# A change to a kernel

A Trainium2 kernel in raw Bass. Each change is traced through the code before it is run; then its result is given, and at the end why.

## The inputs

From the reference program:

~~~python
D_MODEL = 1024
BATCH = 1
SEQ = 256
DEPTH = 2
EPS = 1e-6
A_GROUPS = 4
A_GROUP_DIM = 128
A_CHUNK = 128
A_WIDTH = A_GROUPS * A_GROUP_DIM
B_WINDOWS = (2, 4, 8, 16)
B_GROUPS = 4
B_GROUP_DIM = 128
B_WIDTH = B_GROUPS * B_GROUP_DIM
C_HEADS = 8
C_HEAD = 64
C_WIDTH = C_HEADS * C_HEAD
C_DECAY_LORA = 64
C_AAA_LORA = 64
C_GATE_LORA = 128
C_LORA = C_DECAY_LORA + C_AAA_LORA + C_GATE_LORA
C_PROJ = 3 * C_WIDTH + C_LORA
C_GN_EPS = 64e-5
D_HEADS = 8
D_HEAD = 64
D_WIDTH = D_HEADS * D_HEAD
D_GROUPS = 2
D_STATE = 128
D_CONV = 4
D_CHUNK = 128
D_CONV_DIM = D_WIDTH + 2 * D_GROUPS * D_STATE
N_BRANCH = 4
BRANCH_WIDTH = 512
IN_SPLITS = (2 * A_WIDTH, B_WIDTH, C_PROJ, D_WIDTH, D_CONV_DIM, D_HEADS, N_BRANCH * D_MODEL)
IN_DIM = sum(IN_SPLITS)
D_FF = 3584
N_EXPERTS = 8
TOP_K = 2
N_DENSE = (DEPTH + 1) // 2
N_MOE = DEPTH // 2
kernel_name = 'hybrid_gated_4mixer_moe_trunk'
F32 = jnp.float32
~~~

The reference program's inputs, by name, type and shape:

~~~text
x: float32 [1, 256, 1024]
norm_mix_g: float32 [2, 1024]
w_in: float32 [2, 1024, 8968]
a_ln_g: float32 [2, 512]
a_ln_b: float32 [2, 512]
a_w_s: float32 [2, 4, 128, 128]
a_b_s: float32 [2, 4, 128]
b_w_pool: float32 [2, 4, 128, 128]
b_scale: float32 [2, 512]
c_mix: float32 [2, 1792]
c_w0: float32 [2, 512]
c_w2: float32 [2, 64, 512]
c_a0: float32 [2, 512]
c_a2: float32 [2, 64, 512]
c_g2: float32 [2, 128, 512]
c_k_k: float32 [2, 512]
c_k_a: float32 [2, 512]
c_r_k: float32 [2, 8, 64]
c_ln_g: float32 [2, 512]
c_ln_b: float32 [2, 512]
d_conv_w: float32 [2, 4, 1024]
d_conv_b: float32 [2, 1024]
d_dt_bias: float32 [2, 8]
d_a_log: float32 [2, 8]
d_skip: float32 [2, 8]
d_norm_g: float32 [2, 512]
w_branch: float32 [2, 4, 512, 1024]
w_out: float32 [2, 1024, 1024]
norm_ffn_g: float32 [2, 1024]
ffn_w_gate: float32 [1, 1024, 3584]
ffn_w_up: float32 [1, 1024, 3584]
ffn_w_down: float32 [1, 3584, 1024]
moe_router: float32 [1, 1024, 8]
moe_w_gate: float32 [1, 8, 1024, 3584]
moe_w_up: float32 [1, 8, 1024, 3584]
moe_w_down: float32 [1, 8, 3584, 1024]
norm_final_g: float32 [1024]
~~~

## The kernel

This version passes the check below. Parts that the changes do not touch are left out, as marked.

~~~python
from contextlib import ExitStack
import concourse.bass as bass
from concourse import mybir
F32 = mybir.dt.float32
F32R = mybir.dt.float32r
ALU = mybir.AluOpType
ACT = mybir.ActivationFunctionType
AX_X = mybir.AxisListType.X
P = 128
T = 256
D = 1024
DT = D // P
L = 2
NCH = T // P
FF = 3584
FT = FF // P
E = 8
# ... lines 18 to 21 left out
CAP = 96
BLK = 16
CW = BLK * P
RING = 6
# ... lines 26 to 32 left out
NS = 11
N_SLOTS = 5
# ... lines 35 to 37 left out
N_MERGE = 3 * STEPS
# ... lines 39 to 47 left out
N_LATE = N_MERGE + N_OUT
N_MIX = NZ + N_LATE
N_GU = FT
N_DOWN = DT * FT // BLK
GROUPS = FF // 512
N_FFN = N_GU + N_DOWN
FFN0 = N_MIX
MIX1 = N_MIX + N_FFN
MOE0 = MIX1 + N_MIX
# ... lines 57 to 113 left out
    for stage, bank in uses:
# ... lines 115 to 118 left out
M_PLAN, M_TOTAL = bank_plan(M_USES)
# ... lines 120 to 124 left out
G_PLAN, G_TOTAL = bank_plan(G_USES)
def trunk(nc, x_in, stream, pp_in, cc_in, sw_in, rep_in, out):
    with ExitStack() as ctx:
        def sb(name, shape):
            return ctx.enter_context(nc.sbuf_tensor(name, shape, F32))
        def sem(name):
            return ctx.enter_context(nc.semaphore(name))
# ... lines 132 to 145 left out
        small = sb("small", [P, 256])
        arena_at = -(-nc.sbuf_base // 32) * 32
        arena = sb("arena", [P, 31336])
        def part(name, at, shape):
            return nc.alloc_sbuf_tensor_at(name, [P] + shape, F32R, offset=arena_at + 4 * at)
        ring_low = nc.alloc_sbuf_tensor_at("ring_low", [P, RING, CW], F32R, offset=ring_at)
        gbank = [ctx.enter_context(nc.psum_tensor(f"g{i}", [P, 512], F32)) for i in range(4)]
        mbank = [ctx.enter_context(nc.psum_tensor(f"m{i}", [P, 512], F32)) for i in range(4)]
        def area(at, n):
            return arena[:, at:at + n]
        def tiles(at, n, w=T):
            return area(at, n * w).rearrange("p (n t) -> p n t", n=n)
        def const(name, n=P):
            return cc[:, CC[name]:CC[name] + n]
        def par(l, name, j=0, rows=P):
# ... lines 161 to 165 left out
        ident, ones, heads = const("ident"), const("ones"), const("heads")
# ... lines 167 to 222 left out
        mg_high = part("mg_high", 15976, [DT, T])
# ... lines 224 to 227 left out
        gu = tiles(4096, FT)
        sil = tiles(11264, 7)
        sil2 = area(11264, 1024).rearrange("p (i f) -> p i f", i=2)
        gu_high = part("gu_high", 4096, [FT, T])
        gu_low = part("gu_low", 15976, [FT, T])
        w_high = part("w_high", 23144, [2, CW])
        gu_tmp = area(13056, T)
        crow = tiles(20072, E)
        xg = tiles(18024, DT)
        moe_tmp = area(16000, 512)
# ... lines 238 to 257 stand in the diff
        landed = [sem(f"landed{i}") for i in range(RING)]
        chunks_used = sem("chunks_used")
        g_drained = [sem(f"g_drained{i}") for i in range(4)]
        m_filled = [sem(f"m_filled{i}") for i in range(4)]
# ... lines 262 to 274 left out
        high_ready = sem("high_ready")
        low_ready = sem("low_ready")
# ... lines 277 to 283 left out
        S = {n: sem(n) for n in (
            "conv_done conv_silu dt_raw dt_exp cs_ready seg_ready seg_exp "
            "mt_ready d_endraw d_endexp xde_ready er_ready csc_ready yd_ready ydsq "
            "v_stats v_std vn_ready wm_ready ya_ready pooled zc_mixed lora_ready "
# ... lines 288 to 294 stand in the diff
            eng.wait_ge(m_filled[bank], l * M_TOTAL[bank] + n)
        def m_free(eng, l, stage):
            bank, n = M_PLAN[stage]
            if l * M_TOTAL[bank] + n > 1:
                eng.wait_ge(m_drained[bank], l * M_TOTAL[bank] + n - 1)
        def m_done(eng, l, stage):
            bank, n = M_PLAN[stage]
            eng.wait_ge(m_drained[bank], l * M_TOTAL[bank] + n)
        def g_free(eng, l, unit):
            bank, n = G_PLAN[unit]
            if l * G_TOTAL[bank] + n > 1:
                eng.wait_ge(g_drained[bank], l * G_TOTAL[bank] + n - 1)
        def g_done(eng, l, unit):
            bank, n = G_PLAN[unit]
            eng.wait_ge(g_drained[bank], l * G_TOTAL[bank] + n)
# ... lines 310 to 334 left out
        def half_free(eng, l, m, b):
            at = 2 * (l * N_LATE + m) + b - N_SLOTS
# ... lines 337 to 352 left out
        block = ctx.enter_context(nc.Block())
        @block.sync
        def _(sp):
            first = CC["ident"]
# ... lines 357 to 385 left out
        def _(pe):
            pe.wait_ge(consts_in, 16)
            def mm(o, a, b, start=True, stop=True):
                return pe.matmul(o, a, b, start=start, stop=stop, skip_group_check=True)
            def three(o, high, low, x_high, x_low, start, stop):
                mm(o, high, x_high, start, False)
                mm(o, high, x_low, False, False)
                return mm(o, low, x_high, False, stop)
# ... lines 394 to 416 left out
            def turn(l, stage, parts):
# ... lines 418 to 421 left out
            def project(l, lo, hi):
                for n in range(lo, hi):
                    name, i = Z_UNITS[n]
                    slot = (chunk0(l) + n) % RING
                    split = 1 <= n <= NS
                    if split:
                        pe.wait_ge(low_ready, l * (NS + N_FFN) + n)
                        low = ring_low[:, slot, :].rearrange("p (b m) -> p b m", b=BLK)
                        high = w_high[:, n % 2, :].rearrange("p (b m) -> p b m", b=BLK)
                    else:
                        w = chunk(chunk0(l) + n)
                    if name == "v":
# ... lines 434 to 436 left out
                        wl = ring_low[:, slot, :].rearrange("p (k f) -> p k f", k=4)
                        wh = w_high[:, n % 2, :].rearrange("p (k f) -> p k f", k=4)
# ... lines 439 to 677 left out
            def merge_quarters(l, lo, hi):
                for n in range(lo, hi):
                    (step, unit), part = MERGE_CHUNKS[n // 4], n % 4
                    half, quarter = part // 2, part % 2
                    wh, wl = halves(l, n // 4, half)
# ... lines 683 to 699 left out
            def merge(l):
                merge_quarters(l, SIDE_END, 12 * STEPS)
                for i, b in ((0, 0), (1, 0), (0, 1), (1, 1), (2, 0), (2, 1), (3, 0), (3, 1)):
                    wh, wl = halves(l, N_MERGE + i, b)
                    if b == 0:
                        g_free(pe, l, ("out", i))
                    for j in range(2):
                        for k in range(4):
                            kt = 4 * b + k
# ... lines 709 to 737 left out
            def tokens(i):
                for c in range(NCH):
                    bank, n = G_PLAN[("out", 2 * i + c)]
# ... lines 741 to 752 left out
            def ffn_split():
                low = [ring_low[:, i, :].rearrange("p (b m) -> p b m", b=BLK) for i in range(RING)]
                high = [w_high[:, i, :].rearrange("p (b m) -> p b m", b=BLK) for i in range(2)]
# ... lines 756 to 792 left out
            def expert_chunk(e, n):
                slot = (N_CHUNKS + n) % RING
                pe.wait_ge(landed[slot], e * (16 * N_FFN // RING) + 16 * ((N_CHUNKS + n) // RING + 1))
                return ring[:, slot, :]
            def overflowed(e):
                done = e * (2 * GROUPS + 4) + (FT + 4)
                for n in range(N_GU):
# ... lines 800 to 803 left out
                    for k in range(4):
                        for j in range(4):
                            last = mm(gbank[2 * up + j // 2][:, (j % 2) * T:(j % 2 + 1) * T], w[:, k, j, :], h[:, 4 * half_k + k, :],
                                      half_k == 0 and k == 0 and j % 2 == 0, half_k == 1 and k == 3)
                    last.then_inc(chunks_used, 1)
                pe.wait_ge(ffn_drained, done + 2 * GROUPS)
                for k in range(FT):
                    if k % 2 == 0:
                        w = expert_chunk(e, N_GU + k // 2).rearrange("p (b m) -> p b m", b=BLK)
                    for d in range(DT):
                        last = mm(mbank[d // 2][:, (d % 2) * T:(d % 2 + 1) * T], w[:, (k % 2) * DT + d, :], gu[:, k, :],
# ... lines 815 to 837 stand in the diff
                        k = 2 * i + j
                        o = bank[i % 2][:, j * T:(j + 1) * T]
                        mm(o, ytok_high[:, k * P:(k + 1) * P], back, True, False)
# ... lines 841 to 904 stand in the diff
                pe.wait_ge(S["chosen_ready"], 1)
                mm(mbank[1][:, 16:24], const("incl_up"), chosen[:, 0, :], True, True)
                mm(mbank[1][:, 24:32], ones[:, 0:P], chosen[:, 0, :], False, False)
                mm(mbank[1][:, 24:32], const("incl_up"), chosen[:, 1, :], False, True)
# ... lines 909 to 917 stand in the diff
                    pe.transpose(mbank[0][0:E, c * P:(c + 1) * P], place_tok[:, c, 0:E], ident)
                    last = pe.transpose(mbank[1][0:E, c * P:(c + 1) * P], comb_tok[:, c, 0:E], ident)
                last.then_inc(S["rows_turned"], 1)
# ... lines 921 to 923 left out
                for e in range(E):
                    last = mm(gbank[e // 2][:, (e % 2) * T:(e % 2 + 1) * T], ident[0:E, e:e + 1].to_broadcast([E, P]), routeT[:, 0, :])
# ... lines 926 to 928 left out
            for l in range(L):
# ... lines 930 to 965 left out
        def _(act):
# ... lines 967 to 981 left out
            def evacuate(l, units):
                for unit in units:
                    name, i = unit
                    act.wait_ge(chunks_used, unit_chunk(l, unit) + 1)
                    src = gb(unit)[:, :]
# ... lines 987 to 1149 left out
            def z_high(l, n):
                c = chunk0(l) + n
                act.wait_ge(landed[c % RING], 16 * (c // RING + 1))
                if l and n <= 2:
                    act.wait_ge(chunks_used, chunk0(l))
                A(w_high[:, n % 2, :], ring[:, c % RING, :], ACT.Copy).then_inc(high_ready, 1)
            def split_h(n):
                for i in range(4):
                    act.wait_ge(h_ready, DT * n + 2 * i + 2)
                    A(h_high[:, 2 * i:2 * i + 2, :], h[:, 2 * i:2 * i + 2, :], ACT.Copy).then_inc(S["h_split_high"], 1)
            def high(n):
                slot = (FFN0 + n) % RING
                act.wait_ge(landed[slot], 16 * ((FFN0 + n) // RING + 1))
                A(w_high[:, n % 2, :], ring[:, slot, :], ACT.Copy).then_inc(high_ready, 1)
            def dense():
                for s in range(FT):
                    act.wait_ge(chunks_used, FFN0 + s + 1)
                    if s >= 7:
                        act.wait_ge(ffn_drained, s - 6)
                    A(sil[:, s % 7, :], gbank[s % 4][:, 0:T], ACT.Silu).then_inc(silu_done, 1)
                    high(s + 2)
# ... lines 1171 to 1179 stand in the diff
                    A(ytok_high[:, i * 512:(i + 1) * 512], mbank[2 + i][0:CAP, :], ACT.Copy).then_inc(S["y_ready"], 1)
            def moe_high(n):
                slot = (MOE0 + n) % RING
# ... lines 1183 to 1224 stand in the diff
            def overflowed(e):
                for g in range(GROUPS):
                    act.wait_ge(chunks_used, e * N_FFN + (N_CHUNKS + 4 * g + 2))
                    for i in range(2):
                        A(sil2[:, i, :], gbank[i][:, :], ACT.Silu).then_inc(silu_done, 1)
            for l in range(L):
                norm(lambda i: act.wait_ge(ffn_drained, FT + i + 1) if l else act.wait_ge(x_loaded[i], 16), lambda: filled(act, l, "norm1"),
# ... lines 1232 to 1235 left out
                for n in range(10):
                    act.wait_ge(chunks_used, chunk0(l) + n + 1)
# ... lines 1238 to 1332 left out
        def _(dve):
# ... lines 1334 to 1471 left out
            def mixer_c(l):
# ... lines 1473 to 1478 left out
                q.step(V.tensor_copy(spread.rearrange("p (h m) -> p h m", h=H), along(ident[0:H, 0:H], 64)), S["spread_ready"])
# ... lines 1480 to 1552 left out
                for c in range(NCH):
# ... lines 1554 to 1569 left out
                    for lv in range(LEVELS):
                        z_lows(l, SIDE_AT[f"z{lv}{c}"][1] // 2 + 3)
                        off = cc[:, CC["off"] + lv * P:CC["off"] + (lv + 1) * P]
                        for g in range(2):
                            four = slice(4 * g, 4 * g + 4)
                            filled(dve, l, f"t{g}{lv}{c}")
                            src = mb(f"t{g}{lv}{c}")[:, :].rearrange("p (i t) -> p i t", i=4)
# ... lines 1577 to 1645 left out
            def products(l, lo, hi):
                for n in range(2 * STEPS):
                    step, i = n // 2, n % 2
                    if lo < 4 * MERGE_CHUNKS.index((step, 2)) + 4 <= hi:
# ... lines 1650 to 1662 left out
                        else:
                            dve.wait_ge(merged, 2 * STEPS * l + n)
                            q.add(TT(mg[n % 4], sg_of(step, i).rearrange("p (j t) -> p j t", j=2), mg[n % 4], ALU.add), merged)
                            if i == 1:
                                for p in (n % 4 - 1, n % 4):
                                    dve.wait_ge(S["mg_high_ready"], 4 * l + p + 1)
                                    TT(mg_low[p][:, :, :], mg[p], mg_high[:, 2 * p:2 * p + 2, :], ALU.subtract).then_inc(S["mg_low_ready"], 1)
            def merge(l):
                products(l, SIDE_END, 12 * STEPS)
                z_lows(l, 2 * N_LATE)
                for i in range(N_OUT):
                    unit = ("out", i)
                    dve.wait_ge(chunks_used, unit_chunk(l, unit) + 1)
                    x2 = x[:, 2 * i:2 * i + 2, :]
                    q.add(TT(x2, gb(unit)[:, :].rearrange("p (j t) -> p j t", j=2), x2, ALU.add), g_drained[G_PLAN[unit][0]])
                    if l == 1:
                        g_done(dve, l, unit)
                        for k in (2 * i, 2 * i + 1):
# ... lines 1681 to 1689 stand in the diff
                dve.wait_ge(high_ready, l * (NS + N_FFN) + n)
                slot = (chunk0(l) + n) % RING
                TT(ring_low[:, slot, :], ring[:, slot, :], w_high[:, n % 2, :], ALU.subtract).then_inc(low_ready, 1)
            def split_h(n, i):
                dve.wait_ge(S["h_split_high"], 4 * n + i + 1)
                two = slice(2 * i, 2 * i + 2)
                TT(h_low[i // 2][:, 2 * (i % 2):2 * (i % 2) + 2, :], h[:, two, :], h_high[:, two, :], ALU.subtract).then_inc(S["h_split"], 1)
            def low(n):
                dve.wait_ge(high_ready, NS + n + 1)
                slot = (FFN0 + n) % RING
                TT(ring_low[:, slot, :], ring[:, slot, :], w_high[:, n % 2, :], ALU.subtract).then_inc(low_ready, 1)
            def dense():
                for n in range(FT):
                    low(n + 1)
# ... lines 1704 to 1706 left out
                    TT(gu_tmp, gbank[n % 4][:, T:2 * T], sil[:, n % 7, :], ALU.mult).then_inc(S["gu_part"], 1)
                    dve.wait_ge(S["gu_part"], n * 2 + 1)
                    V.tensor_copy(gu_high[:, n, :], gu_tmp).then_inc(S["gu_part"], 1)
# ... lines 1710 to 1713 left out
                for i in range(4):
                    if i < 3:
                        dve.wait_ge(ffn_pair, i + 1)
                    else:
                        dve.wait_ge(chunks_used, FFN0 + N_FFN)
                    x2 = x[:, 2 * i:2 * i + 2, :]
                    TT(x2, mbank[i][:, :].rearrange("p (j t) -> p j t", j=2), x2, ALU.add).then_inc(ffn_drained, 1)
                dve.wait_ge(ffn_drained, FT + 4)
            def overflowed(e):
                done = e * (2 * GROUPS + 4) + (FT + 4)
                for g in range(GROUPS):
                    dve.wait_ge(chunks_used, e * N_FFN + (N_CHUNKS + 4 * g + 4))
                    for i in range(2):
                        dve.wait_ge(silu_done, e * (2 * GROUPS) + (FT + 2 * g + i + 1))
                        TT(gu[:, 4 * g + 2 * i:4 * g + 2 * i + 2, :], gbank[2 + i][:, :].rearrange("p (j t) -> p j t", j=2),
                           sil2[:, i, :].rearrange("p (j t) -> p j t", j=2), ALU.mult).then_inc(ffn_drained, 1)
                dve.wait_ge(chunks_used, e * N_FFN + (N_CHUNKS + N_FFN))
                m2 = moe_tmp.rearrange("p (j t) -> p j t", j=2)
                for i in range(4):
                    x2 = x[:, 2 * i:2 * i + 2, :]
                    dve.wait_ge(S["b_done"], e * 4 + (i + 1))
# ... lines 1735 to 1806 stand in the diff
                    V.memset(mbank[i][0:CAP, :], 0.0).then_inc(S["zeroed"], 1)
                q.add(V.memset(small[:, 82:118], 0.0), v_seq)
                q.step(V.memset(restart, 1.0))
                q.step(V.memset(restart[:, 0:16:8], 0.0))
                merge(1)
                m_done(dve, 1, "norm2")
                q.step(V.reciprocal(tok_scale, tok_rms), S["scale_ready"])
                dve.wait_ge(m_filled[1], L * M_TOTAL[1] + 1)
                flat2 = lambda i: rt[:, 16 * i:16 * i + 16]
                r3 = lambda i: flat2(i).rearrange("p (c e) -> p c e", c=NCH)
                v1, v2, dd = small[:, 32:34], small[:, 34:36], small[:, 36:38]
                p1, p2_ = small[:, 40:42], small[:, 42:44]
                logits = mbank[1][:, 0:16].rearrange("p (c e) -> p c e", c=NCH)
                def pick(lg, top, first):
                    q.step(V.tensor_reduce(top, lg, AX_X, ALU.max))
                    q.step(TT(r3(4), lg, along(top, E), ALU.is_equal))
                    q.step(V.tensor_tensor_scan(flat2(5), restart, flat2(4), 0.0, ALU.mult, ALU.add))
                    q.step(V.scalar_tensor_tensor(flat2(first), flat2(5), 1.0, flat2(4), ALU.is_equal, ALU.mult))
# ... lines 1825 to 1828 left out
                q.step(TT(dd, v1, v2, ALU.subtract))
                q.step(TT(dd, dd, tok_scale, ALU.mult), S["logits_top"])
                for c in range(NCH):
# ... lines 1832 to 1838 stand in the diff
                for c in range(NCH):
                    htok_lows(1, c)
                dve.wait_ge(S["probs"], 1)
                q.add(TT(r3(4), r3(1), along(p1, E), ALU.mult), v_seq)
                q.step(TT(r3(5), r3(2), along(p2_, E), ALU.mult))
                q.step(TT(comb_tok[:, :, 0:E], r3(4), r3(5), ALU.add), S["comb_ready"])
                V.memset(back.bitcast(F32), 0.0).then_inc(S["back_ready"], 1)
            def htok_lows(i, c):
                dve.wait_ge(S["htok_high_ready"], 2 * i + c + 1)
                two = slice(i * 512, (i + 1) * 512)
                V.scalar_tensor_tensor(htok_low[:, c, two], gbank[2 * i + c][:, :], tok_scale[:, c:c + 1], htok_high[:, c, two],
                                       ALU.mult, ALU.subtract).then_inc(S["htok_low_ready"], 1)
            def again():
                own = Count(dve, S["rows_ready"])
                for c in range(NCH):
                    own.step(V.tensor_scalar(rstd[:, c * P:(c + 1) * P], ident, tok_scale[:, c:c + 1], None, ALU.mult))
# ... lines 1855 to 1903 left out
def kernel(x, norm_mix_g, w_in, a_ln_g, a_ln_b, a_w_s, a_b_s, b_w_pool, b_scale, c_mix, c_w0, c_w2, c_a0, c_a2, c_g2,
# ... lines 1905 to 1940 left out
    for l in range(L):
        put = {"norm_mix": cols(f(norm_mix_g)[l]), "norm_ffn": cols(f(norm_ffn_g)[l]), "mix": cols(f(c_mix)[l]), "w0": cols(f(c_w0)[l]),
# ... lines 1943 to 1952 left out
    for l in range(L):
        put = {"w_s": f(a_w_s)[l].transpose(2, 0, 1).reshape(P, 512), "pool": f(b_w_pool)[l].transpose(1, 0, 2).reshape(P, 512),
# ... lines 1955 to 1966 left out
    put = {"ident": i == j, "ones": np.ones((P, T)), "heads": i // 64 == j // 64, "strict_up": i < j, "incl_up": i <= j,
# ... lines 1968 to 1972 left out
           "slots": np.tile(np.arange(CAP), (P, 1)), "slot": np.arange(P)[:, None]}
# ... lines 1974 to 1988 left out
~~~

## The check

Each version is built for the chip and then run in the instruction-level simulator with its race detector on. The run must end, and the outputs must be finite and agree with the reference within bounds. A version can fail by a data race, a semaphore race, a deadlock, NaN or inf, wrong values, a read of memory that it has not written, or a refusal by the build. The simulator fills memory that was never written with NaN and refuses most reads of bytes that still belong to an earlier tile.

## Change 1, to the kernel above

~~~diff
--- before.py
+++ after.py
@@ -238,20 +238,20 @@
         routeT = area(16512, 1024)[0:E].rearrange("p (i t) -> p i t", i=4)
         rt = area(17536, 256)
         htok_high = part("htok_high", 22120, [NCH, D])
-        htok_low = part("htok_low", 27776, [NCH, D])
-        hg_high = part("hg_high", 24168, [DT, CAP])
-        hg_low = part("hg_low", 27000, [DT, CAP])
-        we_high = [part(f"we_high{i}", at, [CW]) for i, at in enumerate((0, CW, 24936))]
+        htok_low = part("htok_low", 27752, [NCH, D])
+        hg_high = part("hg_high", 26216, [DT, 2 * CAP])
+        hg_low = part("hg_low", 29800, [DT, 2 * CAP])
+        we_high = [part(f"we_high{i}", at, [CW]) for i, at in enumerate((0, CW, 24168))]
         eu_high = part("eu_high", 4096, [FT, CAP])
         eu_low = part("eu_low", 6784, [FT, CAP])
         sil_tok = area(9472, 1024)[0:CAP].rearrange("p (b f) -> p b f", b=2)
         hid_tok = area(10496, 1024)[0:CAP].rearrange("p (b f) -> p b f", b=2)
-        put_r = part("put_r", 13952, [NCH, CAP])
+        put_r = part("put_r", 13312, [NCH, 2 * CAP])
         put = put_r[:, :, :].bitcast(F32)
         back = part("back", 14144, [T])[0:CAP, :]
         ytok_high = part("ytok_high", 14400, [D])[0:CAP, :]
         ytok_low = part("ytok_low", 11520, [D])[0:CAP, :]
-        tok_scale, tok_rms, slot_scale = small[:, 44:46], small[:, 46:48], small[0:CAP, 48:49]
+        tok_scale, tok_rms, slot_scale = small[:, 44:46], small[:, 46:48], small[0:CAP, 48:50]
         restart = small[:, 64:80]
         comb_tok = small[:, 82:100].rearrange("p (c e) -> p c e", c=NCH)
         place_tok = small[:, 100:118].rearrange("p (c e) -> p c e", c=NCH)
@@ -288,7 +288,7 @@
             "cum_ready e_ready kr_ready krsq ss_ready ss_sqrt rk_ready ab_ready x_ready "
             "s0_ready cent osq yc_ready gated b_done logits_top probs comb_ready xg_ready scale_ready chosen_ready htok_high_ready htok_low_ready slot_ready back_turned y_low_out rows_in rows_ready rows_turned crow_filled h_again "
             "out_ready counted htok_done flag_ready put_ready back_ready "
-            "by_head_ready spread_ready sr_ready vr_ready reset_ready y_high_ready y_low_ready mg_high_ready mg_low_ready hg_filled hg_high_ready hg_ready silu_tok hid_ready hid_turned eu_high_ready eu_ready y_ready zeroed back_filled back_drained h_split h_split_high gu_part").split()}
+            "by_head_ready spread_ready sr_ready vr_ready reset_ready y_high_ready y_low_ready mg_high_ready mg_low_ready hg_filled weights_filled hg_high_ready hg_ready silu_tok hid_ready hid_turned eu_high_ready eu_ready y_ready zeroed back_filled back_drained h_split h_split_high gu_part").split()}
         flag = ctx.enter_context(nc.sbuf_tensor("flag", [P, 2], mybir.dt.int32))
         def filled(eng, l, stage):
             bank, n = M_PLAN[stage]
@@ -815,23 +815,31 @@
                                   k == 0 and d % 2 == 0, k == FT - 1)
                     if k % 2:
                         last.then_inc(chunks_used, 1)
-            def gather(e):
-                for src in (htok_high, htok_low):
-                    if src is htok_low:
-                        pe.wait_ge(S["htok_low_ready"], 4)
-                    for i in range(2):
-                        for j in range(4):
-                            for c in range(NCH):
-                                k = 4 * i + j
-                                last = mm(mbank[i][:, j * CAP:(j + 1) * CAP], src[:, c, k * P:(k + 1) * P], put_r[:, c, :],
-                                          src is htok_high and j == 0 and c == 0, src is htok_low and c == 1)
-                        if src is htok_low:
-                            if i:
-                                pe.wait_ge(S["comb_ready"], 1)
-                                for c in range(NCH):
-                                    last = mm(mbank[1][0:CAP, 4 * CAP:4 * CAP + 1], put[:, c, :],
-                                              comb_tok[:, c, e:e + 1] if isinstance(e, int) else comb_tok[:, c, bass.ds(e, 1)], c == 0, c == 1)
-                            last.then_inc(S["hg_filled"], 1)
+            def gather(pair, first=False):
+                def block(src, i, j):
+                    k = 2 * i + j
+                    for c in range(NCH):
+                        last = mm(gbank[i][:, j * 2 * CAP:(j + 1) * 2 * CAP], src[:, c, k * P:(k + 1) * P], put_r[:, c, :],
+                                  src is htok_high and j == 0 and c == 0, src is htok_low and c == 1)
+                    return last
+                if first:
+                    for i in range(4):
+                        if i % 2 == 0:
+                            pe.wait_ge(S["htok_low_ready"], i + 2)
+                        for j in range(2):
+                            block(htok_high, i, j)
+                for i in range(4):
+                    for src in ((htok_low,) if first else (htok_high, htok_low)):
+                        for j in range(2):
+                            last = block(src, i, j)
+                    last.then_inc(S["hg_filled"], 1)
+                pe.wait_ge(S["comb_ready"], 1)
+                for par in range(2):
+                    for c in range(NCH):
+                        weight = comb_tok[:, c, par:par + 1] if first else comb_tok[:, c, bass.ds(pair * 2 + (2 + par), 1)]
+                        last = mm(mbank[1][0:CAP, 4 * CAP + par:4 * CAP + par + 1], put[:, c, par * CAP:(par + 1) * CAP], weight,
+                                  par == 0 and c == 0, c == 1)
+                last.then_inc(S["weights_filled"], 1)
             def give_back(lo, bank=mbank):
                 for i in (lo, lo + 1):
                     for j in range(2):
@@ -841,64 +849,78 @@
                         last = mm(o, ytok_low[:, k * P:(k + 1) * P], back, False, True)
                     last.then_inc(S["back_filled"], 1)
             def experts():
-                low = [ring_low[:, i, :].rearrange("p (k f) -> p k f", k=4) for i in range(RING)]
-                high = [we_high[i][:, :].rearrange("p (k f) -> p k f", k=4) for i in range(3)]
-                with pe.Fori(0, E) as e:
-                    groups = e * GROUPS
-                    for n in range(N_FFN):
-                        if n == 0:
-                            pe.wait_ge(S["hg_ready"], e * 2 + 2)
-                        if n < N_GU and n % 4 == 0:
-                            pe.wait_ge(S["hid_ready"], groups + max(n // 4 - 1, 0))
-                        if n >= N_GU and n % 2 == 0:
-                            pe.wait_ge(S["eu_ready"], groups + ((n - N_GU) // 2 + 1))
-                        pe.wait_ge(low_ready, e * N_FFN + (L * NS + N_FFN + n + 1))
-                        wl, wh = low[(MOE0 + n) % RING], high[n % 3]
-                        for k in range(4):
-                            if n < N_GU:
-                                bank = gbank[2 * (n // 4 % 2) + n % 4 // 2]
-                                kt = 4 * (n % 2) + k
-                                last = three(bank[0:CAP, :], hg_high[:, kt, :], hg_low[:, kt, :], wh[:, k, :], wl[:, k, :],
-                                             kt == 0, kt == DT - 1)
-                            else:
-                                kt = 2 * (n - N_GU) + k // 2
-                                last = three(mbank[2 + k % 2][0:CAP, :], eu_high[:, kt, :], eu_low[:, kt, :], wh[:, k, :], wl[:, k, :],
-                                             kt == 0, kt == FT - 1)
-                        last.then_inc(chunks_used, 1)
-                        if n == 2:
-                            pe.wait_ge(S["y_low_out"], e * 2 + 2)
-                            pe.wait_ge(S["back_ready"], e * 2 + 1)
-                            pe.wait_ge(S["slot_ready"], e + 1)
-                            give_back(0)
-                        if n == 4:
-                            pe.wait_ge(S["back_drained"], e * 4 + 2)
-                            give_back(2)
-                        if n >= 6 and (n - 6) % 4 == 0 and n <= 30:
-                            g = (n - 6) // 4
-                            pe.wait_ge(S["hid_ready"], groups + (g + 1))
-                            if g == 0:
-                                pe.wait_ge(S["back_drained"], e * 4 + 4)
-                                for c in range(NCH):
-                                    last = pe.transpose(mbank[c][0:CAP, 4 * CAP:4 * CAP + P], put[:, c, :], ident)
-                                last.then_inc(S["back_turned"], 1)
-                            elif g == 1:
-                                pe.wait_ge(S["back_ready"], e * 2 + 3)
-                            else:
-                                pe.wait_ge(S["eu_ready"], groups + (g - 1))
-                            for j in range(4):
-                                last = pe.transpose(mbank[g % 2][:, j * CAP:(j + 1) * CAP], hid_tok[:, g % 2, j * P:(j + 1) * P],
-                                                    ident[0:CAP, 0:CAP])
-                            last.then_inc(S["hid_turned"], 1)
-                        if n == 36:
-                            pe.wait_ge(S["put_ready"], e * NCH + 2 * NCH)
-                            pe.wait_ge(S["eu_ready"], groups + GROUPS)
-                            gather(e + 1)
-                pe.wait_ge(S["slot_ready"], E + 1)
-                pe.wait_ge(S["hg_ready"], 2 * E + 2)
+                with pe.Fori(0, E // 2 - 1) as pair:
+                    for par in range(2):
+                        expert(lambda n, c: pair * (2 * n) + (par * n + c), lambda n, c: pair * n + c, par)
+                        if par:
+                            pe.wait_ge(S["put_ready"], pair * (2 * NCH) + 4 * NCH)
+                            pe.wait_ge(S["eu_ready"], pair * (2 * GROUPS) + 2 * GROUPS)
+                            gather(pair)
+                        expert_end(lambda n, c: pair * (2 * n) + (par * n + c), par)
+                for par in range(2):
+                    expert(lambda n, c: (E - 2 + par) * n + c, lambda n, c: (E // 2 - 1) * n + c, par)
+                    expert_end(lambda n, c: (E - 2 + par) * n + c, par)
                 pe.wait_ge(S["y_low_out"], 2 * E + 2)
                 pe.wait_ge(S["back_ready"], 2 * E + 1)
                 give_back(0)
                 give_back(2, gbank)
+            def expert_pass(at, n, par):
+                wl = ring_low[:, (MOE0 + n) % RING, :].rearrange("p (k f) -> p k f", k=4)
+                wh = we_high[n % 3][:, :].rearrange("p (k f) -> p k f", k=4)
+                pe.wait_ge(low_ready, at(N_FFN, L * NS + N_FFN + n + 1))
+                for k in range(4):
+                    if n < N_GU:
+                        bank = gbank[2 * (n // 4 % 2) + n % 4 // 2]
+                        kt, mine = 4 * (n % 2) + k, slice(par * CAP, (par + 1) * CAP)
+                        last = three(bank[0:CAP, :], hg_high[:, kt, mine], hg_low[:, kt, mine], wh[:, k, :], wl[:, k, :],
+                                     kt == 0, kt == DT - 1)
+                    else:
+                        kt = 2 * (n - N_GU) + k // 2
+                        last = three(mbank[2 + k % 2][0:CAP, :], eu_high[:, kt, :], eu_low[:, kt, :], wh[:, k, :], wl[:, k, :],
+                                     kt == 0, kt == FT - 1)
+                last.then_inc(chunks_used, 1)
+            LAST_PART = 37
+            def expert(at, pair_at, par):
+                for n in range(LAST_PART):
+                    if n < 2 and par == 0:
+                        pe.wait_ge(S["hg_ready"], pair_at(4, 2 * n + 2))
+                    if n == 2 and par == 0:
+                        pe.wait_ge(S["hg_ready"], pair_at(4, 4))
+                    if n < N_GU and n % 4 == 0:
+                        pe.wait_ge(S["hid_ready"], at(GROUPS, max(n // 4 - 1, 0)))
+                    if n >= N_GU and n % 2 == 0:
+                        pe.wait_ge(S["eu_ready"], at(GROUPS, (n - N_GU) // 2 + 1))
+                    expert_pass(at, n, par)
+                    if n == 2:
+                        pe.wait_ge(S["y_low_out"], at(2, 2))
+                        pe.wait_ge(S["back_ready"], at(2, 1))
+                        if par == 0:
+                            pe.wait_ge(S["slot_ready"], pair_at(1, 1))
+                        give_back(0)
+                    if n == 4:
+                        pe.wait_ge(S["back_drained"], at(4, 2))
+                        give_back(2)
+                    if n >= 6 and (n - 6) % 4 == 0 and n <= 30:
+                        g = (n - 6) // 4
+                        pe.wait_ge(S["hid_ready"], at(GROUPS, g + 1))
+                        if g == 0:
+                            pe.wait_ge(S["back_drained"], at(4, 4))
+                            for c in range(NCH):
+                                last = pe.transpose(mbank[c][0:CAP, 4 * CAP:4 * CAP + P], put[:, c, par * CAP:(par + 1) * CAP], ident)
+                            last.then_inc(S["back_turned"], 1)
+                        elif g == 1:
+                            pe.wait_ge(S["back_ready"], at(2, 3))
+                        else:
+                            pe.wait_ge(S["eu_ready"], at(GROUPS, g - 1))
+                        for j in range(4):
+                            last = pe.transpose(mbank[g % 2][:, j * CAP:(j + 1) * CAP], hid_tok[:, g % 2, j * P:(j + 1) * P],
+                                                ident[0:CAP, 0:CAP])
+                        last.then_inc(S["hid_turned"], 1)
+            def expert_end(at, par):
+                for n in range(LAST_PART, N_FFN):
+                    if n >= N_GU and n % 2 == 0:
+                        pe.wait_ge(S["eu_ready"], at(GROUPS, (n - N_GU) // 2 + 1))
+                    expert_pass(at, n, par)
             def router():
                 routed(3)
                 tokens(1)
@@ -909,9 +931,9 @@
                 mm(mbank[1][:, 32:40], ones[:, 0:P], chosen[:, 0, :], False, False)
                 mm(mbank[1][:, 32:40], ones[:, 0:P], chosen[:, 1, :], False, True).then_inc(S["counted"], 1)
                 pe.wait_ge(S["flag_ready"], 1)
-                pe.wait_ge(S["put_ready"], NCH)
+                pe.wait_ge(S["put_ready"], 2 * NCH)
                 pe.wait_ge(S["htok_high_ready"], 4)
-                gather(0)
+                gather(0, True)
             def again():
                 pe.wait_ge(S["back_drained"], 4 * E + 4)
                 for c in range(NCH):
@@ -1171,9 +1193,10 @@
                 for n in range(FT + 2, N_FFN):
                     act.wait_ge(chunks_used, FFN0 + n - 1)
                     high(n)
-            def gathered():
-                for i in range(2):
-                    A(hg_high[:, 4 * i:4 * i + 4, :], mbank[i][:, 0:4 * CAP].rearrange("p (j s) -> p j s", j=4), ACT.Copy)\
+            def gathered(pair_at):
+                for i in range(4):
+                    act.wait_ge(S["hg_filled"], pair_at(4, i + 1))
+                    A(hg_high[:, 2 * i:2 * i + 2, :], gbank[i][:, 0:4 * CAP].rearrange("p (j s) -> p j s", j=2), ACT.Copy)\
                         .then_inc(S["hg_high_ready"], 1)
             def output():
                 for i in range(2):
@@ -1183,42 +1206,47 @@
                 act.wait_ge(landed[slot], 16 * ((MOE0 + n) // RING + 1))
                 act.wait_ge(chunks_used, MOE0 - N_OUT)
                 A(we_high[n][:, :], ring[:, slot, :], ACT.Copy).then_inc(high_ready, 1)
-            def expert_part(e, n, turn=0):
+            def expert_part(at, n):
                 slot = (MOE0 + n) % RING
-                act.wait_ge(landed[slot], e * (16 * N_FFN // RING) + turn * (16 * N_FFN // RING) + 16 * ((MOE0 + n) // RING + 1))
-                act.wait_ge(chunks_used, e * N_FFN + turn * N_FFN + (MOE0 + n - 2))
+                act.wait_ge(landed[slot], at(16 * N_FFN // RING, 16 * ((MOE0 + n) // RING + 1)))
+                act.wait_ge(chunks_used, at(N_FFN, MOE0 + n - 2))
                 A(we_high[n % 3][:, :], ring[:, slot, :], ACT.Copy).then_inc(high_ready, 1)
                 if n == 2:
-                    act.wait_ge(chunks_used, e * N_FFN + MOE0)
-                    act.wait_ge(S["back_filled"], e * 4)
+                    act.wait_ge(chunks_used, at(N_FFN, MOE0))
+                    act.wait_ge(S["back_filled"], at(4, 0))
                     act.wait_ge(S["zeroed"], 2)
                     output()
                 if n % 4 == 0 and 4 <= n <= N_GU:
                     g = n // 4 - 1
-                    act.wait_ge(chunks_used, e * N_FFN + (MOE0 + n - 2))
+                    act.wait_ge(chunks_used, at(N_FFN, MOE0 + n - 2))
                     A(sil_tok[:, g % 2, :], gbank[2 * (g % 2)][0:CAP, :], ACT.Silu).then_inc(S["silu_tok"], 1)
                 if n == 9:
-                    act.wait_ge(S["hid_turned"], e * GROUPS + 1)
+                    act.wait_ge(S["hid_turned"], at(GROUPS, 1))
                     for c in range(NCH):
                         A(back[:, c * P:(c + 1) * P], mbank[c][0:CAP, 4 * CAP:4 * CAP + P], ACT.Copy).then_inc(S["back_ready"], 1)
                 if n >= 9 and (n - 9) % 4 == 0 and n <= 33:
                     g = (n - 9) // 4
-                    act.wait_ge(S["hid_turned"], e * GROUPS + (g + 1))
+                    act.wait_ge(S["hid_turned"], at(GROUPS, g + 1))
                     A(eu_high[:, 4 * g:4 * g + 4, :], mbank[g % 2][:, 0:4 * CAP].rearrange("p (j s) -> p j s", j=4), ACT.Copy)\
                         .then_inc(S["eu_high_ready"], 1)
-                if n == 39:
-                    act.wait_ge(S["hg_filled"], e * 2 + 4)
-                    gathered()
             def experts():
-                act.wait_ge(S["hg_filled"], 2)
-                gathered()
-                with act.Fori(0, E - 1) as e:
+                gathered(lambda n, c: c)
+                with act.Fori(0, E // 2 - 1) as pair:
+                    for par in range(2):
+                        at = lambda n, c: pair * (2 * n) + (par * n + c)
+                        after = lambda n, c: pair * (2 * n) + (par * n + n + c)
+                        for n in range(2, N_FFN):
+                            expert_part(at, n)
+                            if par and n == 39:
+                                gathered(lambda n, c: pair * n + (n + c))
+                        for n in range(2):
+                            expert_part(after, n)
+                for e in (E - 2, E - 1):
                     for n in range(2, N_FFN):
-                        expert_part(e, n)
-                    for n in range(2):
-                        expert_part(e, n, 1)
-                for n in range(2, N_FFN):
-                    expert_part(E - 1, n)
+                        expert_part(lambda n, c: e * n + c, n)
+                    if e < E - 1:
+                        for n in range(2):
+                            expert_part(lambda n, c: (e + 1) * n + c, n)
                 act.wait_ge(chunks_used, N_CHUNKS)
                 act.wait_ge(S["back_filled"], 4 * E)
                 output()
@@ -1681,9 +1709,9 @@
                             ins = V.tensor_scalar(xg[:, k, :], x[:, k, :], par(l, "norm_ffn", k), None, ALU.mult)
                             (q.add(ins, S["xg_ready"]) if k % 2 else q.add(ins, v_seq))
                         if i in (1, 2):
-                            expert_low(0, i - 1)
-            def expert_low(e, n, turn=0):
-                dve.wait_ge(high_ready, e * N_FFN + turn * N_FFN + (L * NS + N_FFN + n + 1))
+                            expert_low(lambda n, c: c, i - 1)
+            def expert_low(at, n):
+                dve.wait_ge(high_ready, at(N_FFN, L * NS + N_FFN + n + 1))
                 slot = (MOE0 + n) % RING
                 TT(ring_low[:, slot, :], ring[:, slot, :], we_high[n % 3][:, :], ALU.subtract).then_inc(low_ready, 1)
             def z_low(l, n):
@@ -1735,72 +1763,77 @@
                     TT(m2, mbank[i][:, :].rearrange("p (j t) -> p j t", j=2), over(crow[:, e, :], 2), ALU.mult).then_inc(ffn_drained, 1)
                     dve.wait_ge(ffn_drained, done + (2 * GROUPS + i + 1))
                     TT(x2, m2, x2, ALU.add).then_inc(S["b_done"], 1)
-            def put_tokens(e):
-                for c in range(NCH):
-                    ins = V.tensor_scalar(put_r[:, c, :], const("slots", CAP), 1.0, place_tok[:, c, e:e + 1] if isinstance(e, int)
-                                          else place_tok[:, c, bass.ds(e, 1)], ALU.add, ALU.is_equal)
-                    ins.then_inc(S["put_ready"], 1)
-            def gathered():
-                for i in range(2):
-                    TT(hg_low[:, 4 * i:4 * i + 4, :], mbank[i][:, 0:4 * CAP].rearrange("p (j s) -> p j s", j=4),
-                       hg_high[:, 4 * i:4 * i + 4, :], ALU.subtract).then_inc(S["hg_ready"], 1)
-            def give_back(e, lo, bank=mbank):
+            def put_tokens(pair, first=False):
+                for par in range(2):
+                    for c in range(NCH):
+                        place = place_tok[:, c, par:par + 1] if first else place_tok[:, c, bass.ds(pair * 2 + (2 + par), 1)]
+                        ins = V.tensor_scalar(put_r[:, c, par * CAP:(par + 1) * CAP], const("slots", CAP), 1.0, place, ALU.add, ALU.is_equal)
+                        ins.then_inc(S["put_ready"], 1)
+            def gathered(pair_at):
+                for i in range(4):
+                    dve.wait_ge(S["hg_high_ready"], pair_at(4, i + 1))
+                    TT(hg_low[:, 2 * i:2 * i + 2, :], gbank[i][:, 0:4 * CAP].rearrange("p (j s) -> p j s", j=2),
+                       hg_high[:, 2 * i:2 * i + 2, :], ALU.subtract).then_inc(S["hg_ready"], 1)
+                dve.wait_ge(S["weights_filled"], pair_at(1, 1))
+                V.tensor_copy(slot_scale, mbank[1][0:CAP, 4 * CAP:4 * CAP + 2]).then_inc(S["slot_ready"], 1)
+            def give_back(at, lo, bank=mbank):
                 for i in (lo, lo + 1):
-                    dve.wait_ge(S["back_filled"], e * 4 + (i + 1))
+                    dve.wait_ge(S["back_filled"], at(4, i + 1))
                     x2 = x[:, 2 * i:2 * i + 2, :]
                     TT(x2, bank[i % 2][:, :].rearrange("p (j t) -> p j t", j=2), x2, ALU.add).then_inc(S["back_drained"], 1)
-            def weighed(e):
-                V.tensor_copy(slot_scale, mbank[1][0:CAP, 4 * CAP:4 * CAP + 1]).then_inc(S["slot_ready"], 1)
-            def expert_part(e, n, turn=0):
-                expert_low(e, n, turn)
+            def expert_part(at, pair_at, n, par):
+                expert_low(at, n)
                 if n == 2:
                     for i in range(2):
-                        dve.wait_ge(S["y_ready"], e * 2 + (i + 1))
+                        dve.wait_ge(S["y_ready"], at(2, i + 1))
                         TT(ytok_low[:, i * 512:(i + 1) * 512], mbank[2 + i][0:CAP, :], ytok_high[:, i * 512:(i + 1) * 512],
                            ALU.subtract).then_inc(S["y_low_out"], 1)
                 if n == 4:
-                    give_back(e, 0)
+                    give_back(at, 0)
                 if n == 6:
-                    give_back(e, 2)
+                    give_back(at, 2)
                 if n >= 6 and (n - 6) % 4 == 0 and n <= 30:
                     g = (n - 6) // 4
-                    dve.wait_ge(chunks_used, e * N_FFN + (MOE0 + 4 * g + 4))
-                    dve.wait_ge(S["silu_tok"], e * GROUPS + (g + 1))
-                    dve.wait_ge(S["hid_turned"], e * GROUPS + max(g - 1, 0))
-                    if g == 0:
-                        dve.wait_ge(S["slot_ready"], e + 1)
-                    V.scalar_tensor_tensor(hid_tok[:, g % 2, :], gbank[2 * (g % 2) + 1][0:CAP, :], slot_scale, sil_tok[:, g % 2, :],
+                    dve.wait_ge(chunks_used, at(N_FFN, MOE0 + 4 * g + 4))
+                    dve.wait_ge(S["silu_tok"], at(GROUPS, g + 1))
+                    dve.wait_ge(S["hid_turned"], at(GROUPS, max(g - 1, 0)))
+                    if g == 0 and par == 0:
+                        dve.wait_ge(S["slot_ready"], pair_at(1, 1))
+                    V.scalar_tensor_tensor(hid_tok[:, g % 2, :], gbank[2 * (g % 2) + 1][0:CAP, :], slot_scale[:, par:par + 1], sil_tok[:, g % 2, :],
                                            ALU.mult, ALU.mult).then_inc(S["hid_ready"], 1)
                 if n >= 10 and (n - 10) % 4 == 0 and n <= 34:
                     g = (n - 10) // 4
-                    dve.wait_ge(S["eu_high_ready"], e * GROUPS + (g + 1))
+                    dve.wait_ge(S["eu_high_ready"], at(GROUPS, g + 1))
                     TT(eu_low[:, 4 * g:4 * g + 4, :], mbank[g % 2][:, 0:4 * CAP].rearrange("p (j s) -> p j s", j=4),
                        eu_high[:, 4 * g:4 * g + 4, :], ALU.subtract).then_inc(S["eu_ready"], 1)
-                if n == 10:
-                    dve.wait_ge(S["back_turned"], e + 1)
-                    put_tokens(e + 1)
-                if n == 40:
-                    dve.wait_ge(S["hid_turned"], e * GROUPS + GROUPS)
-                    dve.wait_ge(S["hg_high_ready"], e * 2 + 4)
-                    gathered()
-                    weighed(e + 1)
             def experts():
-                dve.wait_ge(S["hg_high_ready"], 2)
-                gathered()
-                weighed(0)
-                with dve.Fori(0, E - 1) as e:
+                gathered(lambda n, c: c)
+                with dve.Fori(0, E // 2 - 1) as pair:
+                    for par in range(2):
+                        at = lambda n, c: pair * (2 * n) + (par * n + c)
+                        after = lambda n, c: pair * (2 * n) + (par * n + n + c)
+                        for n in range(2, N_FFN):
+                            expert_part(at, lambda n, c: pair * n + c, n, par)
+                            if par and n == 10:
+                                dve.wait_ge(S["back_turned"], at(1, 1))
+                                put_tokens(pair)
+                            if par and n == 40:
+                                gathered(lambda n, c: pair * n + (n + c))
+                        for n in range(2):
+                            expert_low(after, n)
+                for e in (E - 2, E - 1):
                     for n in range(2, N_FFN):
-                        expert_part(e, n)
-                    for n in range(2):
-                        expert_part(e, n, 1)
-                for n in range(2, N_FFN):
-                    expert_part(E - 1, n)
+                        expert_part(lambda n, c: e * n + c, lambda n, c: (E // 2 - 1) * n + c, n, e % 2)
+                    if e < E - 1:
+                        for n in range(2):
+                            expert_low(lambda n, c: (e + 1) * n + c, n)
                 for i in range(2):
                     dve.wait_ge(S["y_ready"], 2 * E + i + 1)
                     TT(ytok_low[:, i * 512:(i + 1) * 512], mbank[2 + i][0:CAP, :], ytok_high[:, i * 512:(i + 1) * 512],
                        ALU.subtract).then_inc(S["y_low_out"], 1)
-                give_back(E, 0)
-                give_back(E, 2, gbank)
+                at = lambda n, c: E * n + c
+                give_back(at, 0)
+                give_back(at, 2, gbank)
             def router():
                 for i in (2, 3):
                     dve.wait_ge(m_drained[i], L * M_TOTAL[i])
@@ -1832,7 +1865,7 @@
                     htok_lows(0, c)
                 dve.wait_ge(S["counted"], 1)
                 q.step(TT(place_tok[:, :, 0:E], mbank[1][:, 16:32].rearrange("p (c e) -> p c e", c=NCH), r3(0), ALU.mult))
-                put_tokens(0)
+                put_tokens(0, True)
                 q.step(V.tensor_reduce(small[:, 80:81], mbank[1][:, 32:40], AX_X, ALU.max))
                 q.step(V.tensor_scalar(small[:, 80:81], small[:, 80:81], CAP + 0.5, None, ALU.is_gt))
                 q.step(V.tensor_copy(flag[:, 0:1], small[:, 80:81]), S["flag_ready"])
~~~

### Trace

1. Hunks, in order.
- Buffers: `htok_low`, `hg_high`, `hg_low`, `we_high[2]` and `put_r` move. The `hg` and `put` parts double to 2*CAP = 192 columns. `slot_scale` becomes `small[0:CAP, 48:50]`.
- Semaphores: `weights_filled` is added.
- PE `gather`: serves a pair of experts, into `gbank[0..3]`, with two weight columns in `mbank[1]`.
- PE `experts`: loops over 3 pairs plus a tail of two, and is split at chunk 37.
- PE `router`: `put_ready` wait becomes 4; `gather(0, True)`.
- ACT: `gathered` takes four pieces from `gbank`; `expert_part` takes `at`.
- DVE: `expert_low` takes `at`; `put_tokens`, `gathered` and `expert_part` go by pairs; `weighed` is folded into `gathered`.

2. Space, in fp32 columns of the arena (31336).
- `htok_high` is 22120..24168, `we_high[2]` 24168..26216, `hg_high` 26216 + 8*192 = 27752, `htok_low` 27752 + 2048 = 29800, `hg_low` 29800 + 1536 = 31336. These abut and end exactly at the arena's end.
- `put_r` is 13312 + 2*192 = 13696. `gu_tmp` ends at 13312, `ytok_low` at 12544, and `back` begins at 14144. No overlap.
- `w_high` (23144..27240) lies under `we_high[2]` and `hg_high`. `moe_high` is gated by `act.wait_ge(chunks_used, MOE0 - N_OUT)`, while chunk 2 goes through `expert_part` and waits for MOE0 chunks. `hg_high` follows the gather. The printed `w_high` readers (dense and layer-1 z) are over by then.
- Other tenants of 29824 upward, of 13312, and of `small` column 49 are in lines left out.

3. Does the first gather overwrite token banks still being read? `htok_lows(i, c)` reads `gbank[2 * i + c]`. PE waits `htok_high_ready` 4, so ACT's high halves are done. At i = 0 it waits `htok_low_ready` 2, which covers banks 0 and 1. At i = 2 it waits 4, which covers banks 2 and 3 and completes `htok_low` before any low block. The order (0,0), (0,1), (1,0), (1,1) is the DVE's program order, and its queue is FIFO. Closed.

4. Accumulation flags. In bank i, start is true only for `src is htok_high and j == 0 and c == 0`. Block j = 1 occupies columns 192..383, finds clear bits and overwrites on c = 0, then accumulates. The Trainium skill's PSUM page gives exactly this idiom: `first_mm` only on the first matmul of the bank × quadrant, with disjoint columns. The bank holds 2*192 = 384 of 512 columns. In `mbank[1]`, columns 384 and 385 on 96 partitions use one start, `par == 0 and c == 0`, and the second column overwrites where bits are clear. Removing the old start on columns 0..383 therefore leaves no stale sum.

5. Does the `mbank[1]` weight write meet DVE's router reads? `place_tok` reads 16:32 and the reduce reads 32:40; both precede `comb_ready` on DVE, and PE waits `comb_ready` 1 before the weights. `logits` is read earlier still. `gather(0, True)` signals the four `hg_filled` before that wait, so no new cycle arises there.

6. Counts by pair.
- `put_ready`: the first `put_tokens` gives 4, matching `2 * NCH`. In pair 0, par = 1 it reaches 8, and PE waits 0*4 + 8. In pair 2 it reaches 16, and the wait is 2*4 + 8 = 16.
- `hg_filled`: 4 after the first gather. In pair 0, ACT waits `pair_at(4, i + 1)` = 4 + i + 1 = 5..8; in pair 2 the values are 13..16.
- `weights_filled` and `slot_ready`: 1 initially, then 2, 3, 4. The tail waits `(E // 2 - 1) * 1 + 1` = 4.
- `hg_ready`: the tail waits 3*4 + 2 = 14, then 16. Four gathers of 4 make 16.
- The next pair's columns are `pair * 2 + (2 + par)`: 2, 3 up to 6, 7. The tail gathers nothing, so the removed waits for a ninth gather had nothing left to guard.

7. Can PE's chunk 0 start too early with only `hg_ready` 2? Chunk 0 uses kt 0..3, written by `gathered` pieces 0 and 1 as `2 * i:2 * i + 2`. Chunk 1 uses kt 4..7 and waits for 4. Chunk 0 writes `gbank[0]`, already drained at count 1, while DVE may read `gbank[2]` or `[3]`. Chunk 2 writes `gbank[1]`, drained at count 2. No bank is shared.

8. Loop gather at par = 1, after chunk 36.
- All `gbank` groups are consumed, because chunk 30 (g = 6) waited `hid_ready` at 7 groups. That increment is DVE's, after the SiLU it waited for.
- `mbank[1]` columns 0..383 are free by `eu_ready` at pair*14 + 14. Columns 384..511 were copied out before the `back_ready` wait at g = 1.
- `hg_high` may be rewritten: its PE readers are chunks 0..27, DVE's read in `gathered` was covered by PE's `hg_ready` waits, and `hg_filled` comes from a later PE matmul. The tensor-engine page states that MATMULs complete in program order.
- `slot_scale` may be rewritten without the old `hid_turned` wait, since `weights_filled` follows PE's wait on the last `hid_ready`.

9. Deadlock around chunks 37 to 40? `eu_ready` 7 needs DVE n = 34 and ACT n = 33, both earlier. ACT n = 39 waits chunks through 36, which PE finishes before gathering, and then waits `hg_filled`. ACT n = 40 needs chunk 37, which PE runs in `expert_end` after the gather; its low half came from DVE n = 37. DVE n = 40 waits for ACT's high 40, then for `hg_high_ready` and `weights_filled`. PE never waits in the gather on that DVE step. The chain is acyclic.

10. `put_r` rewritten at DVE n = 10 of par = 1: `back_turned` at(1,1) = 2*pair + 2 covers both experts' transposes. The earlier gather and weight reads precede them on PE. PE's back transpose reads `par * CAP:(par + 1) * CAP`, the right half.

11. Give-back. At par = 0, chunk 2 waits `slot_ready` before overwriting `mbank[1]`. At par = 1 that count was met already, and the `mbank[0..1]` contents were drained by `eu_ready` at chunk 40. The final give-back waits `y_low_out` 18 and `back_ready` 17, which the 8 experts plus the initial steps supply.

12. Names and operands. `par` is a local or parameter in the changed functions. `merge` still finds the outer `par(l, ...)`, since it does not assign it. The `at` lambdas are called while `par` holds the right value. For pair p they give e = 2p + par; in the tail e is 6 and 7, with `e % 2` as par. `slot_scale[:, par:par + 1]` is a [96, 1] scalar starting at partition 0. DVE's new read takes one PSUM input, `mbank[1]`, and writes SBUF. All are legal.

13. Weighing: every printed count, bank handover and region closes. The riskiest new access is the gather into `gbank`, closed by the `htok_low_ready` waits at first use and by `hid_ready` in the loop. What remains is unseen tenants of `small` column 49, of 13312 and of the arena's upper end. The forecast is a pass.

Verdict before the run: it passes the check (chance of passing: 86 in 100).

### Result

The version passed the check. It also gave the right result on a Trainium2 chip.

## Why change 1 passed

A near version failed with a data race:

~~~text
PsumBankConflict: PSUM bank conflict (core 0): PE WRITE(g2) and the earlier DVE READ(g2) both use PSUM bank 2, partitions 0-31, and nothing orders them: the earlier instruction is DVE instruction #936 and engine PE is only synchronized with DVE instructions through #935.
[cut]
~~~

From that version to this one:

~~~diff
--- before.py
+++ after.py
@@ -825,7 +825,8 @@
                 if first:
                     for i in range(4):
+                        if i % 2 == 0:
+                            pe.wait_ge(S["htok_low_ready"], i + 2)
                         for j in range(2):
                             block(htok_high, i, j)
-                    pe.wait_ge(S["htok_low_ready"], 4)
                 for i in range(4):
                     for src in ((htok_low,) if first else (htok_high, htok_low)):
@@ -853,4 +854,6 @@
                         expert(lambda n, c: pair * (2 * n) + (par * n + c), lambda n, c: pair * n + c, par)
                         if par:
+                            pe.wait_ge(S["put_ready"], pair * (2 * NCH) + 4 * NCH)
+                            pe.wait_ge(S["eu_ready"], pair * (2 * GROUPS) + 2 * GROUPS)
                             gather(pair)
                         expert_end(lambda n, c: pair * (2 * n) + (par * n + c), par)
@@ -914,7 +917,4 @@
                                                 ident[0:CAP, 0:CAP])
                         last.then_inc(S["hid_turned"], 1)
-                if par:
-                    pe.wait_ge(S["put_ready"], pair_at(2 * NCH, 4 * NCH))
-                    pe.wait_ge(S["eu_ready"], at(GROUPS, GROUPS))
             def expert_end(at, par):
                 for n in range(LAST_PART, N_FFN):
~~~

The riskiest place is the first gather, because it moves from `mbank[0..1]` into all four `gbank` banks. DVE's `htok_lows(i, c)` still reads `gbank[2 * i + c]`, which holds the tokens.

In the near version `gather(0, True)` began its high blocks behind only the router's waits. In DVE program order, the `flag_ready` copy follows `htok_lows(0, c)` and stands directly before the `htok_lows(1, c)` loop. So `flag_ready` orders the reads of banks 0 and 1, but not those of 2 and 3. The message fits: PE is synchronized through #935 (likely the flag copy), and #936 reads g2 (likely `htok_lows(1, 0)`) while `block(htok_high, 2, 0)` writes it. The old `pe.wait_ge(S["htok_low_ready"], 4)` came only after those writes.

The passing version waits inside the loop with `pe.wait_ge(S["htok_low_ready"], i + 2)`. At i = 2 this is 4, so all four subtractions are complete before g2 and g3 are touched. The rest of the diff moves the `put_ready` and `eu_ready` waits out of `expert` into the pair loop. In `expert` the tail at par = 1 would have waited for `put_ready` 3*4 + 8 = 20, where `put_tokens` supplies only 16; the printed message does not report that second fault. Before the change the high blocks wrote `mbank[0..1]`, so a late wait was enough there.

The deciding rule is in the message and in the Trainium skill's PSUM page: a TensorE write and a VectorE read of one bank and quadrant must be ordered. Shared memory is not ordered by the engines themselves.

The trace in hindsight. Step 3 decided it: it names the four reads, and the wait of 4 before banks 2 and 3.

Step 11 is false in part: "which the 8 experts plus the initial steps supply". `back_ready` 17 is the initial memset plus 8*2 copies, but `y_low_out` 18 is 8*2 plus the two final subtractions at `2 * E + i + 1`, with no initial step.

The other counts recompute as written. Step 2 left open the unseen tenants of `small` column 49, the arena above 29824 and 13312; step 13 rested on them too. The pass and the correct chip result show no harm there on the paths run. Whether the overflow path ran is not shown.

To carry over. When an accumulation moves into PSUM banks that another engine is still evacuating, check that the wait covering each bank's last read stands before the first matmul into that bank, not merely before the consumer of the evacuated data.
